# A change to a kernel

A Trainium2 kernel in Tile. Each change is traced through the code before it is run; then its result is given, and at the end why.

## The inputs

From the reference program:

~~~python
D_MODEL = 1024
BATCH = 1
SEQ = 1024
DEPTH = 1
N_BRANCHES = 4
BRANCH_WIDTH = 512
RMS_EPS = 1e-6
S5_GROUP = 16
S5_GROUPS = BRANCH_WIDTH // S5_GROUP
S5_STATE = 64
S5_DT_MIN = 1e-3
S5_DT_MAX = 1e-1
POOL_WINDOWS = (2, 4, 8, 16)
POOL_GROUP = BRANCH_WIDTH // len(POOL_WINDOWS)
SCONV_WIDTH = 3
MLSTM_HEADS = 4
MLSTM_HEAD_DIM = BRANCH_WIDTH // MLSTM_HEADS
MLSTM_CONV_WIDTH = 4
MLSTM_CHUNK = 64
MLSTM_F_BIAS_LO = 3.0
MLSTM_F_BIAS_HI = 6.0
IN_SIZES = (BRANCH_WIDTH, BRANCH_WIDTH,
            BRANCH_WIDTH, BRANCH_WIDTH,
            BRANCH_WIDTH, BRANCH_WIDTH, BRANCH_WIDTH, BRANCH_WIDTH,
            2 * BRANCH_WIDTH, BRANCH_WIDTH, BRANCH_WIDTH, MLSTM_HEADS, MLSTM_HEADS, BRANCH_WIDTH,
            N_BRANCHES * D_MODEL)
N_IN = sum(IN_SIZES)
kernel_name = 'hybrid_s5_pool_sconv_mlstm_gated_parallel'
_first_inputs = setup_inputs
_narrow_inputs = setup_inputs
~~~

The reference program's inputs, by name, type and shape:

~~~text
x: float32 [1, 1024, 1024]
norm_pre_w: float32 [1, 1024]
norm_post_w: float32 [1, 1024]
w_in: float32 [1, 1024, 10760]
s5_A_re: float32 [1, 32, 64]
s5_A_im: float32 [1, 32, 64]
s5_log_dt: float32 [1, 32]
s5_B_re: float32 [1, 32, 64, 16]
s5_B_im: float32 [1, 32, 64, 16]
s5_C_re: float32 [1, 32, 16, 64]
s5_C_im: float32 [1, 32, 16, 64]
s5_D: float32 [1, 512]
s5_w_glu: float32 [1, 512, 512]
pool_w: float32 [1, 4, 128, 128]
pool_scale: float32 [1, 512]
sconv_w: float32 [1, 3, 512]
mlstm_conv_w: float32 [1, 4, 1024]
mlstm_b_i: float32 [1, 4]
mlstm_b_f: float32 [1, 4]
mlstm_norm_w: float32 [1, 512]
w_branch: float32 [1, 4, 512, 1024]
w_out: float32 [1, 1024, 1024]
~~~

## The kernel

This version passes the check below. Parts that the changes do not touch are left out, as marked.

~~~python
import math
from contextlib import ExitStack
import concourse.bass as bass
import concourse.tile as tile
from concourse import mybir
from concourse._compat import with_exitstack
from concourse.masks import make_identity
F32 = mybir.dt.float32
F32R = mybir.dt.float32r
I32 = mybir.dt.int32
AF = mybir.ActivationFunctionType
ALU = mybir.AluOpType
PSUM = bass.MemoryType.PSUM
DRAM = bass.MemoryType.DRAM
P = 128
T = 1024
D = 1024
W = 512
HALF = 512
EPS = 1e-6
C_S5U, C_S5Z, C_PU, C_PZ = 0, 512, 1024, 1536
C_SX, C_SB, C_SC, C_SZ = 2048, 2560, 3072, 3584
C_QK, C_V, C_O, C_IF, C_MZ, C_G = 4096, 5120, 5632, 6144, 6152, 6664
AHEAD = 100
WARM = 14
GATES = tuple((b, d) for b in (3, 0, 1, 2) for d in (0, 2, 4, 6))
EARLY = ((0,), (1,), (2,), (3, 4))
ORDER = (3, 0, 1, 2)
PACE = 2
ML_TICKS = 3
DMA_SCRATCH = 1024
CFG = {"wr": 4, "w": 8, "ws": 3, "u": 3, "g": 12, "m": 4, "mm": 5, "sd": 3, "g2": 17}
MAGIC = 12582912.0
LOG2E = 1.4426950408889634
LN2_HI = 0.693359375
LN2_LO = -2.12194440e-4
TWO_PI = 2.0 * math.pi
# ... lines 38 to 40 left out
ATANH = [1.0 / (2 * k + 1) for k in range(9)]
class Kern:
    def __init__(self, ctx, tc, io):
        self.ctx, self.tc, self.nc, self.io = ctx, tc, tc.nc, io
        self.n = 0
    def nm(self, s):
        self.n += 1
        return f"{s}_{self.n}"
    def setup(self):
        tc, nc, ctx = self.tc, self.nc, self.ctx
        pool = lambda name, bufs=1, **kw: ctx.enter_context(tc.tile_pool(name=name, bufs=bufs, **kw))
        self.const = pool("const")
        self.bp = pool("blk", 14)
        self.wp = Tags(pool("wp"), CFG)
        self.gp = Tags(pool("gp"), CFG)
        self.mmp = pool("mm", CFG["mm"], space=PSUM)
        self.sdp = pool("sd", CFG["sd"], space=PSUM)
        self.dr = pool("dr", 1, space=DRAM)
        self.g2 = None
        self.sides = []
        self.ident = self.const.tile([P, P], F32, name="ident")
        make_identity(nc, self.ident)
        self.tri = self.const.tile([P, P], F32, name="tri")
        nc.gpsimd.memset(self.tri, 1.0)
        nc.gpsimd.affine_select(out=self.tri, in_=self.tri, pattern=[[1, P]], compare_op=ALU.is_ge,
                                fill=0.0, base=0, channel_multiplier=-1)
        warm = self.const.tile([P, 1], F32, name="warm")
        nc.vector.memset(warm, 1.0)
        nc.scalar.activation(out=warm, in_=warm, func=AF.Sqrt)
        d = lambda name, shape: self.dr.tile(shape, F32, name=name)
# ... lines 71 to 76 left out
    def blk(self, shape, dt, name):
        return self.bp.tile(shape, dt, tag="blk", name=self.nm(name))
    def slot(self, name, shape=(P, HALF), dt=F32, two=False):
        if two:
            return self.g2.tile(list(shape), dt, tag="g2", name=self.nm(name))
        return self.gp.tile(list(shape), dt, tag="g", name=self.nm(name))
    def stage(self, name, shape=(P, HALF)):
        return self.gp.tile(list(shape), F32, tag="m", name=self.nm(name))
    def u(self, name, shape=(P, HALF)):
        return self.wp.tile(list(shape), F32, tag="u", name=self.nm(name))
    def bank(self, name, shape=(P, HALF)):
        return self.mmp.tile(list(shape), F32, tag="mm", name=self.nm(name))
    def side(self, shape, name):
        return self.sdp.tile(shape, F32, tag="sd", name=self.nm(name))
    def tick(self, n=1):
        for _ in range(n):
            self.sides = [g for g in self.sides if next(g, self) is not self]
    def drain(self):
        while self.sides:
            self.tick()
    def ahead(self):
        return self.tc.high_priority(AHEAD)
    def split(self, src, hi, lo, hi_eng="act", lo_eng="pool"):
        nc = self.nc
        if hi_eng == "act":
            nc.scalar.activation(out=hi, in_=src, func=AF.Copy)
        else:
            nc.vector.tensor_copy(out=hi, in_=src)
        eng = nc.gpsimd if lo_eng == "pool" else nc.vector
        eng.tensor_tensor(out=lo, in0=src, in1=hi.bitcast(F32), op=ALU.subtract)
    def wsplit(self, src, kt=4):
        hi = self.wp.tile([P, kt, P], F32R, tag="w", name=self.nm("whi"))
        lo = self.wp.tile([P, kt, P], F32R, tag="w", name=self.nm("wlo"))
        self.split(src, hi, lo)
        return hi, lo
    def wraw(self, src, kt=4):
        raw = self.wp.tile([P, kt, P], F32, tag="wr", name=self.nm("raw"))
        self.nc.sync.dma_start(out=raw, in_=src.rearrange("(k p) c -> p k c", p=P))
        return raw
    def wload(self, src, kt=4):
        return self.wsplit(self.wraw(src, kt), kt)
    def mm3(self, out, w, x, kt=4, more=False):
        n, last = 0, 3 * kt - 1
        for a, b in ((w[0], x[0]), (w[0], x[1]), (w[1], x[0])):
            for k in range(kt):
                self.nc.tensor.matmul(out=out, lhsT=a(k), rhs=b(k), start=(n == 0 and not more), stop=(n == last),
                                      skip_group_check=more)
                n += 1
    @staticmethod
    def ks(pair):
        return tuple((lambda k, t=t: t[:, k, :]) for t in pair)
    def strassen(self, c1, c2, dest, func=AF.Copy, left=None, right=None):
        nc = self.nc
        w = self.io["w_in"][0] if left is None else left
        B = right or self.B
        tt = nc.vector.tensor_tensor
        raw = {}
        with self.ahead():
            for k in (1, 2):
                for i, c in ((1, c1), (2, c2)):
                    raw[i, k] = self.wraw(w[(k - 1) * HALF:k * HALF, c:c + P])
        def prod(src, key, name, ps=None):
            with self.ahead():
                wt = self.wsplit(src)
            more = ps is not None
            if not more:
                ps = self.bank(name)
            self.mm3(ps, self.ks(wt), self.ks(B[key]), more=more)
            self.tick()
            return ps
        def put(i, hf, ps, other=None, op=ALU.add):
            with self.ahead():
                out, view = dest(i, hf)
                if other is None:
                    nc.scalar.activation(out=out, in_=view(ps), func=func)
                    return
                a, b = (other, ps) if op == ALU.subtract else (ps, other)
                tt(out=out, in0=view(a), in1=view(b), op=op)
                if func != AF.Copy:
                    nc.scalar.activation(out=out, in_=out, func=func)
        def add(name, a, b):
            with self.ahead():
                t = self.u(name)
                tt(out=t, in0=a, in1=b, op=ALU.add)
            return t
        def s_tile(name, a, b, op):
            with self.ahead():
                t = self.wp.tile([P, 4, P], F32, tag="ws", name=self.nm(name))
                tt(out=t, in0=a, in1=b, op=op)
            return t
        pa = prod(raw[1, 1], "11", "p1")
        with self.ahead():
            p1 = self.u("p1")
            nc.scalar.activation(out=p1, in_=pa, func=AF.Copy)
        s3 = s_tile("s3", raw[1, 1], raw[2, 1], ALU.subtract)
        pc = prod(s3, "t3", "p7")
        s1 = s_tile("s1", raw[2, 1], raw[2, 2], ALU.add)
        s2 = s_tile("s2", s1, raw[1, 1], ALU.subtract)
        u2 = add("u2", prod(s2, "t2", "p6"), p1)
        u3 = add("u3", pc, u2)
        prod(raw[1, 2], "21", "p2", pa)
        put(0, 0, pa)
        pe = prod(s1, "t1", "p5")
        put(1, 1, pe, u3)
        s4 = s_tile("s4", raw[1, 2], s2, ALU.subtract)
        put(1, 0, prod(raw[2, 2], "t4", "p4"), u3, ALU.subtract)
        prod(s4, "22", "p3", pe)
        put(0, 1, pe, u2)
    def rstd(self, pool, ssq, n, inv, tag):
        nc = self.nc
        v = pool.tile([P, n], F32, tag=tag + "v", name=self.nm("rv"))
        r = pool.tile([P, n], F32, tag=tag + "r", name=self.nm("rr"))
        t = pool.tile([P, n], F32, tag=tag + "t", name=self.nm("rt"))
# ... lines 190 to 192 left out
        if n == 1:
            nc.vector.scalar_tensor_tensor(out=t, in0=r, scalar=v, in1=r, op0=ALU.mult, op1=ALU.mult)
        else:
            nc.vector.tensor_tensor(out=t, in0=r, in1=r, op=ALU.mult)
            nc.vector.tensor_tensor(out=t, in0=t, in1=v, op=ALU.mult)
# ... lines 198 to 200 left out
    def phase0(self):
        nc, io = self.nc, self.io
        x, wpre = io["x"], io["norm_pre_w"]
        names = ("11", "12", "21", "22")
        self.B = {n: (self.blk([P, 4, HALF], F32R, "bh" + n), self.blk([P, 4, HALF], F32R, "bl" + n)) for n in names}
        self.wv, self.wo = [], []
        wb = self.blk([P, D], F32, "wpre")
        self.warm_up()
        xs = {}
        def load(t, parts):
            xs[t] = self.blk([P, 2, D], F32, "x")
            n = D // parts
            for i in range(parts):
                nc.sync.dma_start(out=xs[t][:, 0, i * n:(i + 1) * n], in_=x[0, t * P:(t + 1) * P, i * n:(i + 1) * n])
        E = mybir.EngineType
        with self.tc.manual_schedule(engines={E.SP, E.Activation, E.DVE, E.Pool}):
            load(0, 2)
            nc.sync.dma_start(out=wb, in_=wpre.partition_broadcast(P))
            raw = [self.wp.tile([P, HALF], F32, tag="wr" if k < 4 else "ws", name=self.nm("raw")) if k < 7 else self.stage("raw")
                   for k in range(8)]
            hl = []
            for k in range(8):
                two = k < 6
                hl.append((self.slot("o2h", dt=F32R, two=two), self.slot("o2l", dt=F32R, two=two)))
            self.wv = hl
            def fetch(k):
                nc.sync.dma_start(out=raw[k], in_=io["w_in"][0, k * P:(k + 1) * P, C_V:C_V + HALF])
            def hi(k):
                nc.scalar.activation(out=hl[k][0], in_=raw[k], func=AF.Copy)
            def lo(k, eng):
                eng.tensor_tensor(out=hl[k][1], in0=raw[k], in1=hl[k][0].bitcast(F32), op=ALU.subtract)
            ve, po = nc.vector, nc.gpsimd
            for k in range(4):
                fetch(k)
            load(1, 1)
            for k in range(4, 8):
                fetch(k)
            self.norm(0, xs[0], wb)
            for k in range(3):
                hi(k)
# ... lines 241 to 245 left out
            lo(3, ve)
            self.norm(1, xs[1], wb)
            for k in range(4, 8):
                hi(k)
                lo(k, po if k % 2 == 0 else ve)
            self.turn(1, xs[1])
        for t in range(2, 8):
# ... lines 253 to 255 left out
    def warm_up(self):
        nc = self.nc
        z = self.u("z")
        nc.vector.memset(z, 0.0)
        ps = self.bank("warm")
        for _ in range(WARM):
            nc.tensor.matmul(out=ps, lhsT=z[:, 0:P].bitcast(mybir.dt.bfloat16)[:, 0:P], rhs=z.bitcast(mybir.dt.bfloat16)[:, 0:HALF], start=True, stop=True)
    def norm(self, t, xh, wb):
        nc = self.nc
        xt, hn = xh[:, 0, :], xh[:, 1, :]
        ssq = self.const.tile([P, 1], F32, name=self.nm("ssq"))
        if t == 0:
            sq = self.const.tile([P, 2], F32, name="ssq2")
# ... lines 269 to 278 left out
    def turn(self, t, xh):
        nc = self.nc
        hn = xh[:, 1, :]
        for kk in range(2):
            ps = self.side([P, 4, P], "tp")
            for k in range(4):
                c = (kk * 4 + k) * P
                nc.tensor.transpose(out=ps[:, k, :], in_=hn[:, c:c + P], identity=self.ident)
            bh, bl = self.B[f"{kk + 1}{t // 4 + 1}"]
            s = slice((t % 4) * P, (t % 4 + 1) * P)
            nc.scalar.activation(out=bh[:, :, s], in_=ps, func=AF.Copy)
            nc.vector.tensor_tensor(out=bl[:, :, s], in0=ps, in1=bh[:, :, s].bitcast(F32), op=ALU.subtract)
    def wload_o2(self, c0, k, alloc):
        nc = self.nc
        raw = self.wp.tile([P, HALF], F32, tag="wr", name=self.nm("raw"))
        nc.sync.dma_start(out=raw, in_=self.io["w_in"][0, k * P:(k + 1) * P, c0:c0 + HALF])
        hi, lo = alloc("o2h"), alloc("o2l")
        self.split(raw, hi, lo)
        return hi, lo
    def proj_o2(self, ws, t):
        ps = self.bank("o2")
        s = slice((t % 4) * P, (t % 4 + 1) * P)
        hh, hl = ((lambda k, i=i: self.B[f"{k // 4 + 1}{t // 4 + 1}"][i][:, k % 4, s]) for i in range(2))
        n = 0
        for k0 in (0, 4):
            for a, wi in ((hh, 0), (hl, 0), (hh, 1)):
                for k in range(k0, k0 + 4):
                    self.nc.tensor.matmul(out=ps, lhsT=a(k), rhs=ws[k][wi], start=(n == 0), stop=(n == 23))
                    n += 1
        return ps
    def combos(self):
        nc = self.nc
        B = self.B
# ... lines 312 to 317 left out
        for k in range(4):
# ... lines 319 to 332 left out
            for key, t in (("t2", t2), ("t3", t3), ("t1", t1)):
                self.split(t, B[key][0][:, k, :], B[key][1][:, k, :], lo_eng="dve" if key == "t2" else "pool")
            full[k] = t2
        return full
    def combos_last(self, full):
        nc, B = self.nc, self.B
        del B["12"]
        B["t4"] = (self.blk([P, 4, HALF], F32R, "bht4"), self.blk([P, 4, HALF], F32R, "blt4"))
        f = lambda key, i, k: B[key][i][:, k, :].bitcast(F32)
        for k in range(4):
            t = full[k]
            nc.vector.tensor_tensor(out=t, in0=t, in1=f("21", 0, k), op=ALU.subtract)
            nc.vector.tensor_tensor(out=t, in0=t, in1=f("21", 1, k), op=ALU.subtract)
            self.split(t, B["t4"][0][:, k, :], B["t4"][1][:, k, :], lo_eng="dve")
    def load_vectors(self):
        nc, io = self.nc, self.io
        rows = self.const.tile([52, P], F32, name="vrows")
        nc.sync.dma_start(out=rows[0:32, :], in_=io["mlstm_conv_w"][0].rearrange("k (t c) -> (k t) c", c=P))
        nc.sync.dma_start(out=rows[32:44, :], in_=io["sconv_w"][0].rearrange("k (t c) -> (k t) c", c=P))
        nc.sync.dma_start(out=rows[44:48, :], in_=io["pool_scale"][0].rearrange("(t c) -> t c", c=P))
        nc.sync.dma_start(out=rows[48:52, :], in_=io["mlstm_norm_w"][0].rearrange("(t c) -> t c", c=P))
        ps = self.side([P, 512], "vps")
        nc.tensor.transpose(out=ps[:, 0:52], in_=rows, identity=self.ident[0:52, 0:52])
        self.vec = self.const.tile([P, 52], F32, name="vec")
        nc.vector.tensor_copy(out=self.vec, in_=ps[:, 0:52])
    def if_weights(self):
        nc = self.nc
        raw = self.u("ifraw", (P, 8, 8))
        nc.sync.dma_start(out=raw, in_=self.io["w_in"][0, :, C_IF:C_IF + 8].rearrange("(k p) c -> p k c", p=P))
        self.wif = []
        for kk in range(2):
            w = self.wp.tile([P, 4, P], F32R, tag="w", name=f"wif{kk}")
            r = raw[:, kk * 4:kk * 4 + 4, :]
            nc.gpsimd.memset(w.bitcast(F32), 0.0)
            nc.vector.tensor_copy(out=w[:, :, 0:8], in_=r)
            nc.vector.tensor_tensor(out=w[:, :, 8:16], in0=r, in1=w[:, :, 0:8].bitcast(F32), op=ALU.subtract)
            self.wif.append(w)
    def if_proj(self):
        nc = self.nc
        self.ifsb = []
        for hf in range(2):
            ps = self.bank("ifp")
            n = 0
            for i in range(2):
                for k in range(8):
                    nc.tensor.matmul(out=ps, lhsT=self.wif[k // 4][:, k % 4, :], rhs=self.B[f"{k // 4 + 1}{hf + 1}"][i][:, k % 4, :],
                                     start=(n == 0), stop=(n == 15))
                    n += 1
            sb = self.u("ifsb", (16, HALF))
            nc.scalar.activation(out=sb, in_=ps[0:16, :], func=AF.Copy)
            self.ifsb.append(sb)
    def mlstm_gates(self):
        nc, io = self.nc, self.io
        ct = lambda shape, name: self.const.tile(shape, F32, name=name)
        tp = self.side([P, 8, 16], "iftp")
        for c in range(8):
            nc.tensor.transpose(out=tp[:, c, :], in_=self.ifsb[c // 4][:, (c % 4) * P:(c % 4 + 1) * P], identity=self.ident[0:16, 0:16])
        ifs = self.u("ifs", (P, 8, 16))
        nc.vector.tensor_copy(out=ifs, in_=tp)
        bias = ct([P, 8], "ifb")
        nc.sync.dma_start(out=bias[:, 0:4], in_=io["mlstm_b_i"].partition_broadcast(P))
        nc.sync.dma_start(out=bias[:, 4:8], in_=io["mlstm_b_f"].partition_broadcast(P))
        gt = ct([P, 8, 8], "gt")
        nc.vector.tensor_tensor(out=gt, in0=ifs[:, :, 0:8], in1=ifs[:, :, 8:16], op=ALU.add)
        nc.vector.tensor_tensor(out=gt, in0=gt, in1=bias.unsqueeze(1).to_broadcast([P, 8, 8]), op=ALU.add)
        gi, gf = gt[:, :, 0:4], gt[:, :, 4:8]
        na, e, z, z2, q, lf = (ct([P, 8, 4], n) for n in ("na", "le", "lz", "lz2", "lq", "lf"))
        nc.vector.scalar_tensor_tensor(out=na, in0=gf, scalar=-1.0, in1=gf, op0=ALU.mult, op1=ALU.min)
        nc.scalar.activation(out=e, in_=na, func=AF.Exp)
# ... lines 402 to 430 left out
        sm = self.const.tile([4, 16], F32, name="sm")
        nc.vector.memset(sm, 0.0)
        self.mrow, self.srow = (self.dr.tile([4, T], F32, name=n) for n in ("mrow", "srow"))
        smscr = self.dr.tile([4, 16], F32, name="smscr")
        last = lambda t, a, b: cv(t)[:, a:b, P - 1:P]
        prev = None
        for hf in range(2):
# ... lines 438 to 441 left out
            M = self.slot("Mrow", (4, HALF))
# ... lines 443 to 460 left out
        for c in range(8):
            nc.tensor.transpose(out=mps[:, c, :], in_=rows["M", c // 4][:, (c % 4) * P:(c % 4 + 1) * P], identity=self.ident[0:4, 0:4])
        self.enm = ct([P, 8, 4], "enm")
        nc.vector.tensor_tensor(out=self.enm, in0=mps, in1=bt, op=ALU.add)
        nc.scalar.activation(out=self.enm, in_=self.enm, func=AF.Exp, scale=-1.0)
        nc.sync.dma_start(out=smscr, in_=sm)
        smb = ct([P, 4, 16], "smb")
        nc.sync.dma_start(out=smb, in_=smscr.partition_broadcast(P))
        self.dec = ct([P, 4, 8], "dec")
        nc.vector.tensor_tensor(out=self.dec, in0=smb[:, :, 0:8], in1=smb[:, :, 8:16], op=ALU.subtract)
        nc.scalar.activation(out=self.dec, in_=self.dec, func=AF.Exp)
        self.ws = ct([P, 8, 4], "wst")
        nc.vector.tensor_tensor(out=self.ws, in0=self.ap, in1=smb[:, :, 8:16].rearrange("p h c -> p c h"), op=ALU.subtract)
        nc.scalar.activation(out=self.ws, in_=self.ws, func=AF.Exp)
    def qk_pair(self, h):
        nc = self.nc
        xc = {(i, hf): None for i in range(2) for hf in range(2)}
        def dest(i, hf):
            xc[i, hf] = self.slot("xc", (P, HALF + 3), two=True)
            return xc[i, hf][:, 3:HALF + 3], lambda t: t
        self.strassen(C_QK + h * P, C_QK + W + h * P, dest)
        out = []
        for i in range(2):
            ct = i * 4 + h
            w = lambda k: self.vec[:, k * 8 + ct:k * 8 + ct + 1]
            nc.gpsimd.memset(xc[i, 0][:, 0:3], 0.0)
            nc.vector.tensor_copy(out=xc[i, 1][:, 0:3], in_=xc[i, 0][:, HALF:HALF + 3])
            res = []
            for hf in range(2):
                x = xc[i, hf]
                acc = self.slot("cacc", two=True)
                nc.scalar.activation(out=acc, in_=x[:, 0:HALF], func=AF.Copy, scale=w(0))
                for k in range(1, 4):
                    nc.vector.scalar_tensor_tensor(out=acc, in0=x[:, k:k + HALF], scalar=w(k), in1=acc, op0=ALU.mult, op1=ALU.add)
                sg = x[:, 0:HALF]
                nc.scalar.activation(out=sg, in_=acc, func=AF.Sigmoid)
                nc.gpsimd.tensor_tensor(out=acc, in0=acc, in1=sg, op=ALU.mult)
                res.append(acc)
            out.append(res)
        return out
    def mlstm_head(self, h, qT, kT):
        nc = self.nc
        sc = float(P) ** -0.5
        cols = slice(h * P, (h + 1) * P)
        st = {}
        def prep(hf):
            hs_ = slice(hf * HALF, (hf + 1) * HALF)
            cs = slice(hf * 4, hf * 4 + 4)
            E = self.slot("E", (P, 4, P))
            nc.sync.dma_start(out=E.rearrange("p c t -> p (c t)"), in_=self.mrow[h:h + 1, hs_].partition_broadcast(P))
            v1 = self.slot("v", (P, 4, P + 1), two=True)
            nc.sync.dma_start(out=v1[:, :, 0:P], in_=self.vscr[hs_, cols].rearrange("(c p) e -> p c e", p=P))
            nc.gpsimd.memset(v1[:, :, P:P + 1], 1.0)
            qs = self.slot("qs")
            nc.sync.dma_start(out=qs, in_=self.srow[h:h + 1, hs_].partition_broadcast(P))
            nc.gpsimd.tensor_tensor(out=E, in0=self.ap[:, cs, h:h + 1].to_broadcast([P, 4, P]), in1=E, op=ALU.subtract)
            nc.gpsimd.affine_select(out=E, in_=E, pattern=[[0, 4], [1, P]], compare_op=ALU.is_ge, fill=-1e30,
                                    base=0, channel_multiplier=-1)
            nc.scalar.activation(out=E, in_=E, func=AF.Exp)
            st[hf] = dict(E=E, v1=v1, qs=qs, cs=cs, hs_=hs_)
        def scores(hf):
            d = st[hf]
            kp = self.side([P, 4, P], "kp")
            sp = self.side([P, 4, P], "sp")
            for c in range(4):
                s = slice(c * P, (c + 1) * P)
                nc.tensor.transpose(out=kp[:, c, :], in_=kT[hf][:, s], identity=self.ident)
            for c in range(4):
                s = slice(c * P, (c + 1) * P)
                nc.tensor.matmul(out=sp[:, c, :], lhsT=kT[hf][:, s], rhs=qT[hf][:, s], start=True, stop=True)
            d["kw"] = self.slot("kw", (P, 4, P))
            nc.vector.tensor_tensor(out=d["kw"], in0=kp, in1=self.ws[:, d["cs"], h:h + 1].to_broadcast([P, 4, P]), op=ALU.mult)
            nc.vector.scalar_tensor_tensor(out=d["E"], in0=sp, scalar=sc, in1=d["E"], op0=ALU.mult, op1=ALU.mult)
            nc.gpsimd.tensor_tensor(out=d["qs"], in0=qT[hf], in1=d["qs"], op=ALU.mult)
        def states(hf):
            d = st[hf]
            d["C"] = self.slot("Cs", (P, 4, P + 1))
            for c2 in range(2):
                cp = self.side([P, 2, 256], "cp")
                n = 1 if (hf and c2) else 2
                for cc in range(n):
                    cl = c2 * 2 + cc
                    nc.tensor.matmul(out=cp[:, cc, 0:P + 1], lhsT=d["kw"][:, cl, :], rhs=d["v1"][:, cl, :], start=True, stop=True)
                for cc in range(n):
                    c = hf * 4 + c2 * 2 + cc
                    o = d["C"][:, c2 * 2 + cc, :]
                    if c == 0:
                        nc.vector.tensor_copy(out=o, in_=cp[:, cc, 0:P + 1])
                    else:
                        nc.vector.scalar_tensor_tensor(out=o, in0=st["C", c], scalar=self.dec[:, h, c:c + 1], in1=cp[:, cc, 0:P + 1],
                                                       op0=ALU.mult, op1=ALU.add)
                    st["C", c + 1] = o
        def outputs(hf, c2):
            d = st[hf]
            if c2 == 0:
                d["hs"] = self.slot("hs", (P, 4, P), two=True)
                d["o"] = self.slot("o", (P, 4, P), two=True)
                nc.sync.dma_start(out=d["o"], in_=self.oscr[d["hs_"], cols].rearrange("(c p) e -> p c e", p=P))
                d["ssq"] = self.const.tile([P, 4], F32, tag="mssq", bufs=2, name=self.nm("mssq"))
                d["den"] = self.const.tile([P, 4], F32, tag="den", bufs=2, name=self.nm("den"))
            hs, o, ssq, den = d["hs"], d["o"], d["ssq"], d["den"]
            npz = self.side([P, 2, 256], "np")
            for cc in range(2):
                cl = c2 * 2 + cc
                c = hf * 4 + cl
                ov = npz[:, cc, 0:P + 1]
                nc.tensor.matmul(out=ov, lhsT=d["E"][:, cl, :], rhs=d["v1"][:, cl, :], start=True, stop=(c == 0))
                if c > 0:
                    nc.tensor.matmul(out=ov, lhsT=d["qs"][:, cl * P:(cl + 1) * P], rhs=st["C", c], start=False, stop=True)
            dv = den[:, c2 * 2:c2 * 2 + 2]
            d0 = hf * 4 + c2 * 2
            nc.vector.tensor_copy(out=dv.unsqueeze(2), in_=npz[:, :, P:P + 1])
            nc.vector.scalar_tensor_tensor(out=dv, in0=dv, scalar=-1.0, in1=dv, op0=ALU.mult, op1=ALU.max)
            nc.vector.tensor_tensor(out=dv.unsqueeze(2), in0=dv.unsqueeze(2), in1=self.enm[:, d0:d0 + 2, h:h + 1], op=ALU.max)
            nc.vector.reciprocal(out=dv, in_=dv)
            for cc in range(2):
                cl = c2 * 2 + cc
                nc.vector.scalar_tensor_tensor(out=hs[:, cl, :], in0=npz[:, cc, 0:P], scalar=den[:, cl:cl + 1],
                                               in1=o[:, cl, :], op0=ALU.mult, op1=ALU.mult)
                jk = self.const.tile([P, P], F32, tag="jk", bufs=1, name=self.nm("jk"))
                nc.scalar.activation(out=jk, in_=hs[:, cl, :], func=AF.Square, accum_out=ssq[:, cl:cl + 1])
            if c2:
                r = self.rstd(self.const, ssq, 4, 1.0 / P, f"ml{hf}")
                nc.gpsimd.tensor_tensor(out=hs, in0=hs, in1=r.unsqueeze(2).to_broadcast([P, 4, P]), op=ALU.mult)
        def store(hf):
            d = st[hf]
            tp = self.side([P, 4, P], "htp")
            for c in range(4):
                nc.tensor.transpose(out=tp[:, c, :], in_=d["hs"][:, c, :], identity=self.ident)
            y = self.stage("yd")
            nc.scalar.activation(out=y, in_=tp.rearrange("p c t -> p (c t)"), func=AF.Copy, scale=self.vec[:, 48 + h:49 + h])
            nc.sync.dma_start(out=self.yscr[3][cols, d["hs_"]], in_=y)
        prep(0)
        for _ in range(ML_TICKS):
            yield
        scores(0)
        prep(1)
        yield
        states(0)
        yield
        outputs(0, 0)
        yield
        outputs(0, 1)
        scores(1)
# ... lines 605 to 614 left out
    def sconv_xc(self, i):
        nc = self.nc
        t = {}
        def dest(j, hf):
            t[j, hf] = self.slot("sx" if j == 0 else "sc", (P, HALF + 2) if j == 0 else (P, HALF))
            return (t[j, hf][:, 2:HALF + 2] if j == 0 else t[j, hf]), lambda a: a
        self.strassen(C_SX + i * P, C_SC + i * P, dest)
        w = lambda k: self.vec[:, 32 + k * 4 + i:33 + k * 4 + i]
        nc.gpsimd.memset(t[0, 0][:, 0:2], 0.0)
        for hf in range(2):
            x = t[0, hf]
            nc.vector.tensor_tensor(out=x[:, 2:HALF + 2], in0=x[:, 2:HALF + 2], in1=t[1, hf], op=ALU.mult)
        nc.vector.tensor_copy(out=t[0, 1][:, 0:2], in_=t[0, 0][:, HALF:HALF + 2])
        for hf in range(2):
# ... lines 629 to 632 left out
        return t[1, 0], t[1, 1]
    def sconv_bz(self, i, acc):
        nc = self.nc
        t = {}
        def dest(j, hf):
            t[j, hf] = self.slot("sb")
            return t[j, hf], lambda a: a
        self.strassen(C_SB + i * P, C_SZ + i * P, dest)
        for hf in range(2):
# ... lines 642 to 647 left out
    def pool_uz(self, i):
        nc = self.nc
        t = {}
        def dest(j, hf):
            t[j, hf] = self.slot("pu", (P, HALF + 16)) if j == 0 else self.slot("pz")
            return (t[j, hf][:, 16:HALF + 16] if j == 0 else t[j, hf]), lambda a: a
        self.strassen(C_PU + i * P, C_PZ + i * P, dest)
        self.sides.append(self.pool_chain(i, t))
    def pool_chain(self, i, t):
# ... lines 657 to 663 left out
        for hf in range(2):
# ... lines 665 to 672 left out
            if hf == 0:
                hd = self.const.tile([P, 16], F32, tag="phd", name=self.nm("phd"))
# ... lines 675 to 693 left out
    def s5_u(self, i):
        t = {}
        def dest(j, hf):
            t[j, hf] = self.slot("s5u")
            v = lambda a: a.rearrange("p (c t) -> p c t", t=8)
            return t[j, hf].rearrange("p (t c) -> p c t", t=8), v
        self.strassen(C_S5U + i * P, C_S5U + (i + 1) * P, dest)
        for (j, hf), u in t.items():
            self.nc.sync.dma_start(out=self.us5[hf, (i + j) * P:(i + j + 1) * P, :], in_=u)
    def s5_exp(self, pool, x, name, want_m1):
        nc = self.nc
        tl = lambda s: pool.tile([P, 16], F32, tag="e", name=name + s)
        xc, k, r, p, s2, ok = (tl(s) for s in ("xc", "k", "r", "p", "s2", "ok"))
        ki = pool.tile([P, 16], I32, tag="e", name=name + "ki")
# ... lines 708 to 721 left out
        ex = pool.tile([P, 16], F32, name=name + "ex")
# ... lines 723 to 726 left out
        em = pool.tile([P, 16], F32, name=name + "em")
        stt(out=em, in0=s2, scalar=-1.0, in1=p, op0=ALU.add, op1=ALU.add)
        return ex, em
    def cmul(self, eng, orr, oi, ar, ai, br, bi, t):
        tt = eng.tensor_tensor
        tt(out=orr, in0=ar, in1=br, op=ALU.mult)
        tt(out=t, in0=ai, in1=bi, op=ALU.mult)
        tt(out=orr, in0=orr, in1=t, op=ALU.subtract)
        tt(out=oi, in0=ar, in1=bi, op=ALU.mult)
        tt(out=t, in0=ai, in1=br, op=ALU.mult)
        tt(out=oi, in0=oi, in1=t, op=ALU.add)
    def s5_gen(self, sp):
        nc, io = self.nc, self.io
        ts, tt, stt = nc.vector.tensor_scalar, nc.vector.tensor_tensor, nc.vector.scalar_tensor_tensor
        tl = lambda name, shape=(P, 16), dt=F32: sp.tile(list(shape), dt, name="s5" + name)
        te = lambda name: sp.tile([P, 16], F32, tag="e", name="s5" + name)
        prow = sp.tile([16, 3, P], F32, tag="m2", name="s5prow")
# ... lines 744 to 748 left out
        Br, Bi = (sp.tile([P, 16, 16], F32, tag="m2", name="s5" + n) for n in ("Br", "Bi"))
# ... lines 750 to 752 left out
        for nm_, dst in (("s5_C_re", Cr), ("s5_C_im", Ci)):
            cin = sp.tile([P, 4, 2, 64], F32, tag="m2", name=self.nm("cin"))
# ... lines 755 to 767 left out
        for gp in range(2):
            nc.sync.dma_start(out=drow[:, gp, :, 0:16], in_=io["s5_D"][0].rearrange("(b j g p) -> g b j p", j=2, g=2, p=16)[gp])
        dps = self.side([64, 2, 8], "dps")
        for gp in range(2):
# ... lines 772 to 777 left out
        for gp in range(2):
# ... lines 779 to 786 left out
        dt, _ = self.s5_exp(sp, ldt2, "e1", False)
# ... lines 788 to 805 left out
        pwr, pwi = (sp.tile([P, 16, 9], F32, tag="m2", name="s5" + n) for n in ("pwr", "pwi"))
# ... lines 807 to 832 left out
        bt = sp.tile([P, 16, 16], F32, tag="s2", name="s5bt")
        b16 = lambda t: t.unsqueeze(2).to_broadcast([P, 16, 16])
        self.cmul(nc.vector, bbr, bbi, Br, Bi, b16(lr), b16(li), bt)
        pt = sp.tile([P, 16, 4], F32, tag="s1", name="s5pt")
# ... lines 837 to 858 left out
        ci = sp.tile([P, 24], I32, tag="s1", name="s5ci")
        nc.gpsimd.iota(ci[:, 0:8], pattern=[[1, 8]], base=0, channel_multiplier=0)
        nc.gpsimd.iota(ci[:, 8:24], pattern=[[8, 16]], base=0, channel_multiplier=0)
        cf = sp.tile([P, 24], F32, tag="s1", name="s5cf")
        nc.vector.tensor_copy(out=cf, in_=ci)
        ph, p2 = (sp.tile([P, 16, 24], F32, tag="m2", name="s5" + n) for n in ("ph", "p2"))
# ... lines 865 to 880 left out
        J = 2
        usv = [self.us5[hf].rearrange("(g p) (t c) -> (p t) g c", p=16, t=8) for hf in range(2)]
        ysv = self.ys5.rearrange("(g p) (t c) -> g t p c", p=16, t=8)
        s1 = lambda name: sp.tile([P, J, P], F32, tag="s1", name=self.nm(name))
        s2 = lambda name: sp.tile([P, 2, J, P], F32, tag="s2", name=self.nm(name))
        def inputs(b):
            V = sp.tile([P, 2 * J, P], F32, tag="m2", name=self.nm("V"))
            for hf in range(2):
                nc.sync.dma_start(out=V[:, :, hf * 64:hf * 64 + 64], in_=usv[hf][:, b * 2 * J:(b + 1) * 2 * J, :])
            return V
        def in_map(b):
            j = slice(b * J, b * J + J)
            wr, wi, wt = s1("wr"), s1("wi"), s1("wt")
            v4 = lambda t: t.rearrange("q j (p t) -> q j p t", t=8)
            pw = lambda t: t[:, j, 1:9].unsqueeze(2).to_broadcast([P, J, 16, 8])
            bb = lambda t: t[:, j, :].unsqueeze(3).to_broadcast([P, J, 16, 8])
            self.cmul(nc.vector, v4(wr), v4(wi), pw(rvr), pw(rvi), bb(bbr), bb(bbi), v4(wt))
            return wr, wi
        def out_map(b):
            j = slice(b * J, b * J + J)
            car = sp.tile([P, J, 9, 16], F32, tag="car", name=self.nm("car"))
            cai = sp.tile([P, J, 9, 16], F32, tag="cai", name=self.nm("cai"))
            cat = sp.tile([P, J, 9, 16], F32, tag="s2", name=self.nm("cat"))
# ... lines 904 to 913 left out
        V, (wr, wi), (car, cai) = inputs(0), in_map(0), out_map(0)
        for b in range(16 // J):
# ... lines 916 to 921 left out
            Wb = sp.tile([P, J, 2, P], F32, tag="m2", name=self.nm("Wb"))
# ... lines 923 to 925 left out
            Tt = sp.tile([P, 2 * J, P], F32, tag="m2", name=self.nm("T"))
# ... lines 927 to 953 left out
            U, Z = s2("U"), s2("Z")
# ... lines 955 to 964 left out
            X = U
# ... lines 966 to 984 left out
            Y = sp.tile([P, 2 * J, P], F32, tag="m2", name=self.nm("Y"))
# ... lines 986 to 993 left out
    def s5_glu(self):
        nc, io = self.nc, self.io
        for hf in range(2):
# ... lines 997 to 1008 left out
            for m in range(4):
# ... lines 1010 to 1022 left out
                yield
    def put_yz(self, yz, key, src, two):
        hi, lo = self.slot("yzh", dt=F32R, two=two), self.slot("yzl", dt=F32R, two=two)
        self.split(src, hi, lo, lo_eng="dve")
        yz[key] = (hi, lo)
    def load_y(self, bi, i, hf):
        y = self.stage("y")
        self.ld = self.nc.sync.dma_start(out=y, in_=self.yscr[bi][i * P:(i + 1) * P, hf * HALF:(hf + 1) * HALF])
        return y
    def load_yz(self, bi, yz):
        for hf in range(2):
            for i in range(4):
                self.put_yz(yz, (i, hf), self.load_y(bi, i, hf), hf == 1 or bi != ORDER[-1])
# ... lines 1036 to 1038 left out
        def dest(j, hf):
            t[j, hf] = self.slot("z")
            return t[j, hf], lambda a: a
        self.strassen(c0 + i * P, c0 + (i + 1) * P, dest)
        for (j, hf), z in t.items():
# ... lines 1044 to 1050 left out
    def gates(self, bi, d):
        t = {}
        def dest(j, hf):
            t[j, hf] = self.slot("sg")
            return t[j, hf], lambda a: a
        c = C_G + bi * D + d * P
        self.strassen(c, c + P, dest, AF.Sigmoid)
        return t
    def part(self, scr, i, hf):
        return scr[i * P:(i + 1) * P, hf * HALF:(hf + 1) * HALF]
    def keep_gates(self, bi, d):
        for (j, hf), sg in self.gates(bi, d).items():
            self.nc.sync.dma_start(out=self.part(self.gscr[bi], d + j, hf), in_=sg)
    def merge(self, w, yz, bi, d, hf):
        nc = self.nc
        sg = self.slot("sg")
# ... lines 1067 to 1083 left out
    def branch_w(self, bi, d):
        with self.ahead():
            return self.wload(self.io["w_branch"][0, bi, :, d * P:(d + 1) * P])
# ... lines 1087 to 1105 left out
    def out_operands(self):
        nc, w = self.nc, self.io["w_out"]
        self.C = {}
        for kk in range(2):
            for nh in range(2):
                hi, lo = self.C[kk, nh] = tuple(self.blk([P, 4, HALF], F32R, n) for n in ("woh", "wol"))
                for k in range(4):
                    t = self.wp.tile([P, HALF], F32, tag="ws", name=self.nm("wo"))
# ... lines 1114 to 1118 left out
    def final_vectors(self):
        nc, io = self.nc, self.io
        self.pw = []
        for nh in range(2):
            t = self.slot("pw", two=True)
            with self.tc.issue_after(self.ld.ins):
                nc.sync.dma_start(out=t, in_=io["norm_post_w"][:, nh * HALF:(nh + 1) * HALF].partition_broadcast(P))
            self.pw.append(t)
    def final(self, t):
# ... lines 1128 to 1137 left out
        ssq = self.const.tile([P, 2], F32, tag="fssq", bufs=2, name=self.nm("fssq"))
        for nh in range(2):
# ... lines 1140 to 1143 left out
            with self.ahead():
                c.append(self.slot("c"))
                nc.vector.tensor_tensor(out=c[nh], in0=ps, in1=self.pw[nh], op=ALU.mult)
                jk = self.stage("jk")
                nc.scalar.activation(out=jk, in_=ps, func=AF.Square, accum_out=ssq[:, nh:nh + 1])
            self.tick()
        with self.ahead():
            nc.vector.tensor_tensor(out=ssq[:, 0:1], in0=ssq[:, 0:1], in1=ssq[:, 1:2], op=ALU.add)
            r = self.rstd(self.const, ssq[:, 0:1], 1, 1.0 / D, f"p0{t % 2}")
        for nh in range(2):
            nc.vector.scalar_tensor_tensor(out=c[nh], in0=c[nh], scalar=r, in1=x[nh], op0=ALU.mult, op1=ALU.add)
            nc.sync.dma_start(out=io["out"][0, rows, nh * HALF:(nh + 1) * HALF], in_=c[nh])
    def run(self):
        nc, tc = self.nc, self.tc
        self.setup()
        with tc.tile_pool(name="g2a", bufs=CFG["g2"]) as self.g2:
            self.phase0()
            self.load_vectors()
            rc = self.const.tile([P, 16], F32, name="rcnt")
            rci = self.const.tile([P, 16], I32, name="rcnti")
            nc.gpsimd.iota(rci, pattern=[[1, 16]], base=1, channel_multiplier=0)
            nc.vector.tensor_copy(out=rc, in_=rci)
            nc.vector.reciprocal(out=rc, in_=rc)
            self.rcnt = rc
            self.if_weights()
            for t in range(8):
                ps = self.proj_o2(self.wv, t)
                st = self.u("vst")
                nc.vector.tensor_copy(out=st, in_=ps)
                nc.sync.dma_start(out=self.vscr[t * P:(t + 1) * P, :], in_=st)
            self.if_proj()
            def alloc(n):
                if len(self.wo) < 4:
                    return self.wp.tile([P, HALF], F32R, tag="w", name=self.nm(n))
                return self.slot(n, dt=F32R)
            for k in range(8):
                self.wo.append(self.wload_o2(C_O, k, alloc))
            full = self.combos()
            for t in range(8):
                ps = self.proj_o2(self.wo, t)
                st = self.u("ost")
                nc.scalar.activation(out=st, in_=ps, func=AF.Sigmoid)
                nc.sync.dma_start(out=self.oscr[t * P:(t + 1) * P, :], in_=st)
                if t == 0:
                    self.sides.append(self.mlstm_gates())
                self.tick()
            self.combos_last(full)
            between = (lambda: self.s5_u(0), lambda: self.s5_u(2), lambda: None, lambda: None)
            for h in range(4):
                qT, kT = self.qk_pair(h)
                self.sides.append(self.mlstm_head(h, qT, kT))
                between[h]()
                for n in EARLY[h]:
                    self.keep_gates(*GATES[n])
            self.drain()
        with tc.tile_pool(name="sp", bufs=1) as sp0:
            s5 = self.s5_gen(Tags(sp0, S5_BUFS))
            self.sides.append(s5)
            for n in range(EARLY[-1][-1] + 1, len(GATES)):
                self.keep_gates(*GATES[n])
            while any(g is s5 for g in self.sides):
                self.tick()
        with tc.tile_pool(name="g2b", bufs=CFG["g2"]) as self.g2:
            for i in (0, 2):
                self.gate_path(0, C_S5Z, i)
            self.sides.append(self.s5_glu())
            for i in (0, 2):
                self.gate_path(3, C_MZ, i)
            self.drain()
            self.ready |= {0, 3}
            merges = self.merges()
            self.sides.append(merges)
            for i in range(4):
                self.pool_uz(i)
# ... lines 1218 to 1231 left out
class Tags:
    def __init__(self, pool, bufs):
        self.pool, self.bufs = pool, bufs
    def tile(self, shape, dt, name, tag=None):
        if tag is None:
            return self.pool.tile(shape, dt, name=name)
        return self.pool.tile(shape, dt, tag=tag, bufs=self.bufs[tag], name=name)
# ... lines 1239 to 1241 left out
def kernel_body(ctx: ExitStack, tc: tile.TileContext, **io):
    Kern(ctx, tc, io).run()
_INS = ['x', 'norm_pre_w', 'norm_post_w', 'w_in', 's5_A_re', 's5_A_im', 's5_log_dt', 's5_B_re', 's5_B_im',
        's5_C_re', 's5_C_im', 's5_D', 's5_w_glu', 'pool_w', 'pool_scale', 'sconv_w', 'mlstm_conv_w',
        'mlstm_b_i', 'mlstm_b_f', 'mlstm_norm_w', 'w_branch', 'w_out']
def build(nc, shapes):
    import numpy as _np
    io = {}
    for name in _INS:
        shape, dtype = shapes[name]
        io[name] = nc.dram_tensor(f"in_{name}_dram", shape, mybir.dt.from_np(_np.dtype(dtype)), kind="ExternalInput").ap()
    io["out"] = nc.dram_tensor("out_0_dram", (1, T, D), F32, kind="ExternalOutput").ap()
    with tile.TileContext(nc, schedule_with_timeline_sim=True) as tc:
        kernel_body(tc, **io)
def kernel(**inputs):
    import numpy as _np
    import concourse.bacc as _bacc
    from concourse.bass_utils import run_bass_kernel_spmd as _run
    nc = _bacc.Bacc("TRN2", target_bir_lowering=False, num_devices=1, dynamic_dma_scratch_size=DMA_SCRATCH)
    arrays = {f"in_{n}_dram": _np.ascontiguousarray(inputs[n]) for n in _INS}
    build(nc, {n: (inputs[n].shape, inputs[n].dtype) for n in _INS})
    r = _run(nc, [arrays], core_ids=[0])
    return r.results[0]["out_0_dram"]
~~~

## The check

Each version is built for the chip and then run in the instruction-level simulator with its race detector on. The run must end, and the outputs must be finite and agree with the reference within bounds. A version can fail by a data race, a semaphore race, a deadlock, NaN or inf, wrong values, a read of memory that it has not written, or a refusal by the build. The simulator fills memory that was never written with NaN and refuses most reads of bytes that still belong to an earlier tile. Tile gives a tile its slot at its first write; tiles of one tag take their slots in the order in which the code first writes them, while other ready work may be reordered; a deadlock over slots is found when the kernel is built.

## Change 1, to the kernel above

~~~diff
--- before.py
+++ after.py
@@ -27,7 +27,6 @@
 EARLY = ((0,), (1,), (2,), (3, 4))
 ORDER = (3, 0, 1, 2)
 PACE = 2
-ML_TICKS = 3
 DMA_SCRATCH = 1024
 CFG = {"wr": 4, "w": 8, "ws": 3, "u": 3, "g": 12, "m": 4, "mm": 5, "sd": 3, "g2": 17}
 MAGIC = 12582912.0
@@ -80,8 +79,8 @@
         if two:
             return self.g2.tile(list(shape), dt, tag="g2", name=self.nm(name))
         return self.gp.tile(list(shape), dt, tag="g", name=self.nm(name))
-    def stage(self, name, shape=(P, HALF)):
-        return self.gp.tile(list(shape), F32, tag="m", name=self.nm(name))
+    def stage(self, name, shape=(P, HALF), dt=F32):
+        return self.gp.tile(list(shape), dt, tag="m", name=self.nm(name))
     def u(self, name, shape=(P, HALF)):
         return self.wp.tile(list(shape), F32, tag="u", name=self.nm(name))
     def bank(self, name, shape=(P, HALF)):
@@ -206,6 +205,9 @@
         self.wv, self.wo = [], []
         wb = self.blk([P, D], F32, "wpre")
         self.warm_up()
+        wrow = self.blk([1, D], F32, "wrow")
+        ones = self.const.tile([1, P], F32, name="ones")
+        nc.vector.memset(ones, 1.0)
         xs = {}
         def load(t, parts):
             xs[t] = self.blk([P, 2, D], F32, "x")
@@ -214,14 +216,18 @@
                 nc.sync.dma_start(out=xs[t][:, 0, i * n:(i + 1) * n], in_=x[0, t * P:(t + 1) * P, i * n:(i + 1) * n])
         E = mybir.EngineType
         with self.tc.manual_schedule(engines={E.SP, E.Activation, E.DVE, E.Pool}):
+            nc.sync.dma_start(out=wrow, in_=wpre)
             load(0, 2)
-            nc.sync.dma_start(out=wb, in_=wpre.partition_broadcast(P))
-            raw = [self.wp.tile([P, HALF], F32, tag="wr" if k < 4 else "ws", name=self.nm("raw")) if k < 7 else self.stage("raw")
+            for i in range(2):
+                ps = self.bank("wps")
+                nc.tensor.matmul(out=ps, lhsT=ones, rhs=wrow[:, i * HALF:(i + 1) * HALF], start=True, stop=True)
+                nc.vector.tensor_copy(out=wb[:, i * HALF:(i + 1) * HALF], in_=ps)
+            raw = [self.wp.tile([P, HALF], F32, tag="wr" if k < 4 else "ws", name=self.nm("raw")) if k < 7 else self.u("raw")
                    for k in range(8)]
             hl = []
             for k in range(8):
-                two = k < 6
-                hl.append((self.slot("o2h", dt=F32R, two=two), self.slot("o2l", dt=F32R, two=two)))
+                alloc = (lambda n: self.slot(n, dt=F32R, two=True)) if k < 6 else (lambda n: self.stage(n, dt=F32R))
+                hl.append((alloc("o2h"), alloc("o2l")))
             self.wv = hl
             def fetch(k):
                 nc.sync.dma_start(out=raw[k], in_=io["w_in"][0, k * P:(k + 1) * P, C_V:C_V + HALF])
@@ -357,16 +363,13 @@
         nc.vector.tensor_copy(out=self.vec, in_=ps[:, 0:52])
     def if_weights(self):
         nc = self.nc
-        raw = self.u("ifraw", (P, 8, 8))
+        raw = self.const.tile([P, 8, 8], F32, name="ifraw")
         nc.sync.dma_start(out=raw, in_=self.io["w_in"][0, :, C_IF:C_IF + 8].rearrange("(k p) c -> p k c", p=P))
-        self.wif = []
-        for kk in range(2):
-            w = self.wp.tile([P, 4, P], F32R, tag="w", name=f"wif{kk}")
-            r = raw[:, kk * 4:kk * 4 + 4, :]
-            nc.gpsimd.memset(w.bitcast(F32), 0.0)
-            nc.vector.tensor_copy(out=w[:, :, 0:8], in_=r)
-            nc.vector.tensor_tensor(out=w[:, :, 8:16], in0=r, in1=w[:, :, 0:8].bitcast(F32), op=ALU.subtract)
-            self.wif.append(w)
+        self.wif = self.const.tile([P, 8 * 16 + 112], F32R, name="wif")
+        nc.gpsimd.memset(self.wif.bitcast(F32), 0.0)
+        w = self.wif[:, 0:P].rearrange("p (k c) -> p k c", c=16)
+        nc.vector.tensor_copy(out=w[:, :, 0:8], in_=raw)
+        nc.vector.tensor_tensor(out=w[:, :, 8:16], in0=raw, in1=w[:, :, 0:8].bitcast(F32), op=ALU.subtract)
     def if_proj(self):
         nc = self.nc
         self.ifsb = []
@@ -375,7 +378,7 @@
             n = 0
             for i in range(2):
                 for k in range(8):
-                    nc.tensor.matmul(out=ps, lhsT=self.wif[k // 4][:, k % 4, :], rhs=self.B[f"{k // 4 + 1}{hf + 1}"][i][:, k % 4, :],
+                    nc.tensor.matmul(out=ps, lhsT=self.wif[:, k * 16:k * 16 + P], rhs=self.B[f"{k // 4 + 1}{hf + 1}"][i][:, k % 4, :],
                                      start=(n == 0), stop=(n == 15))
                     n += 1
             sb = self.u("ifsb", (16, HALF))
@@ -479,30 +482,35 @@
             xc[i, hf] = self.slot("xc", (P, HALF + 3), two=True)
             return xc[i, hf][:, 3:HALF + 3], lambda t: t
         self.strassen(C_QK + h * P, C_QK + W + h * P, dest)
-        out = []
         for i in range(2):
-            ct = i * 4 + h
-            w = lambda k: self.vec[:, k * 8 + ct:k * 8 + ct + 1]
             nc.gpsimd.memset(xc[i, 0][:, 0:3], 0.0)
             nc.vector.tensor_copy(out=xc[i, 1][:, 0:3], in_=xc[i, 0][:, HALF:HALF + 3])
-            res = []
-            for hf in range(2):
-                x = xc[i, hf]
-                acc = self.slot("cacc", two=True)
-                nc.scalar.activation(out=acc, in_=x[:, 0:HALF], func=AF.Copy, scale=w(0))
-                for k in range(1, 4):
-                    nc.vector.scalar_tensor_tensor(out=acc, in0=x[:, k:k + HALF], scalar=w(k), in1=acc, op0=ALU.mult, op1=ALU.add)
-                sg = x[:, 0:HALF]
-                nc.scalar.activation(out=sg, in_=acc, func=AF.Sigmoid)
-                nc.gpsimd.tensor_tensor(out=acc, in0=acc, in1=sg, op=ALU.mult)
-                res.append(acc)
-            out.append(res)
-        return out
-    def mlstm_head(self, h, qT, kT):
+        return xc
+    def qk_conv(self, h, xc, out, i, hf):
+        nc = self.nc
+        ct = i * 4 + h
+        w = lambda k: self.vec[:, k * 8 + ct:k * 8 + ct + 1]
+        x = xc[i, hf]
+        acc = out[i][hf] = self.slot("cacc", two=True)
+        nc.scalar.activation(out=acc, in_=x[:, 0:HALF], func=AF.Copy, scale=w(0))
+        for k in range(1, 4):
+            nc.vector.scalar_tensor_tensor(out=acc, in0=x[:, k:k + HALF], scalar=w(k), in1=acc, op0=ALU.mult, op1=ALU.add)
+            yield
+        sg = x[:, 0:HALF]
+        nc.scalar.activation(out=sg, in_=acc, func=AF.Sigmoid)
+        nc.gpsimd.tensor_tensor(out=acc, in0=acc, in1=sg, op=ALU.mult)
+    def mlstm_head(self, h, xc):
         nc = self.nc
         sc = float(P) ** -0.5
         cols = slice(h * P, (h + 1) * P)
         st = {}
+        qT, kT = out = {}, {}
+        def conv(hf):
+            pair = [self.qk_conv(h, xc, out, i, hf) for i in range(2)]
+            while pair:
+                pair = [g for g in pair if next(g, self) is not self]
+                if pair:
+                    yield
         def prep(hf):
             hs_ = slice(hf * HALF, (hf + 1) * HALF)
             cs = slice(hf * 4, hf * 4 + 4)
@@ -591,11 +599,11 @@
             nc.scalar.activation(out=y, in_=tp.rearrange("p c t -> p (c t)"), func=AF.Copy, scale=self.vec[:, 48 + h:49 + h])
             nc.sync.dma_start(out=self.yscr[3][cols, d["hs_"]], in_=y)
         prep(0)
-        for _ in range(ML_TICKS):
-            yield
+        yield from conv(0)
+        yield
         scores(0)
         prep(1)
-        yield
+        yield from conv(1)
         states(0)
         yield
         outputs(0, 0)
@@ -1169,7 +1177,7 @@
             for t in range(8):
                 ps = self.proj_o2(self.wv, t)
                 st = self.u("vst")
-                nc.vector.tensor_copy(out=st, in_=ps)
+                nc.scalar.activation(out=st, in_=ps, func=AF.Copy)
                 nc.sync.dma_start(out=self.vscr[t * P:(t + 1) * P, :], in_=st)
             self.if_proj()
             def alloc(n):
@@ -1190,8 +1198,7 @@
             self.combos_last(full)
             between = (lambda: self.s5_u(0), lambda: self.s5_u(2), lambda: None, lambda: None)
             for h in range(4):
-                qT, kT = self.qk_pair(h)
-                self.sides.append(self.mlstm_head(h, qT, kT))
+                self.sides.append(self.mlstm_head(h, self.qk_pair(h)))
                 between[h]()
                 for n in EARLY[h]:
                     self.keep_gates(*GATES[n])
~~~

### Trace

1. Hunks in order.
 - `ML_TICKS` goes. `stage` gains `dt` (tag "m", 4 slots).
 - phase0: new `wrow` [1,D] (tag "blk", 14 slots) and `ones` [1,P] in const. `wb` is filled by two K=1 matmuls into tag "mm" and two VectorE copies instead of a broadcast DMA.
 - `raw[7]` moves from "m" to "u". `hl[6]` and `hl[7]` move from "g" to "m".
 - `ifraw` moves to const. `wif` becomes one const tile [P,240] F32R, read through 128-column windows.
 - `qk_pair` returns `xc`. The convolution moves into the generator `qk_conv`, driven from `mlstm_head`.
 - `vst` is evacuated by ScalarE. The head loop passes `xc`.

2. `wb`: who writes it before `norm(0, xs[0], wb)`? `wrow` is loaded by `nc.sync.dma_start(out=wrow, in_=wpre)`. `norm_post_w[:, ...]` shows two-dimensional norm weights, so [1,1024] meets [1,1024]. `ones` is memset on all 128 columns of its one partition. For i=0 and i=1, `lhsT=ones` (1×128) and `rhs` (1×512) give 128×512 fp32, which is 2 KiB, exactly one bank, with start and stop both set. The copies fill columns 0–511 and 512–1023. Every row becomes 1.0·w, the old value.

3. Could the manual order of SP, Activation, DVE and Pool block on these matmuls? The DVE copy waits for PE; PE waits for `wrow` (first on SP) and for `ones`, memset before the block. PE is not in the manual set, and its only earlier work is the warm-up, fed by a memset that also precedes the block. No edge returns to the copy. "mm" has five slots; warm and two wps need three. No cycle.

4. "blk" slots. First writes go `wrow`, x0, `wb`, x1, then the halves of B and later x tiles. `wrow` is last read by the second matmul. Permanent load at the end of phase0 is B with 8 tiles; `wb` makes 9, leaving 5 for x. While `wrow` lives, only x0, `wb` and x1 can be ahead of the first B tiles. `combos` (partly left out) raises B by t1, t2, t3 to 14, by which time `wrow`, `wb` and the x tiles have had their last read in printed use. Fits.

5. "m" and "u". `hl[6]` and `hl[7]` are four tiles, exactly the four "m" slots, each 2 KiB. They are read last in `proj_o2(self.wv, 7)`. The later printed "m" users are `yd`, `y` and `jk`, all after that loop. `raw[7]` follows `z` in "u" (3 slots), and is released by `lo(7, ...)` before the `vst` tiles need to cycle. `raw[7]` is written by `fetch(7)` before `hi(7)`.

6. `wif`: are windows initialised and right? The memset covers all 240 columns. `w` views columns 0–127 as 8×16: columns 16k..16k+7 hold hi, the next 8 hold lo. The lhsT for k=0 is columns 0–127, for k=3 48–175, for k=7 112–239, the last column of the tile. Output rows 0–15 are the hi and lo products of block k. Rows 16–127 collect other blocks' weights, finite and unread, as only `ps[0:16, :]` is copied. Later `gt` adds rows 0–7 to 8–15 as before. The Pool memset and the DVE writes overlap on one tile, and Tile orders such accesses.

7. Generator mechanics. `qT, kT = out = {}, {}` binds `out[0]` to qT and `out[1]` to kT; `acc = out[i][hf] = ...` fills them. In `conv(0)` each trip advances both i=0 and i=1: trips 1, 2, 3 do taps k=1, 2, 3 and yield; trip 4 does sigmoid and product, both generators return `self`, the list empties. Then one yield, `scores(0)`. `conv(1)` ends before `states(0)`, hence before `scores(1)`. So qT[hf] and kT[hf] exist before each read.

8. Does deferring corrupt the halo? `sg = x[:, 0:HALF]` overwrites part of `xc[i, 0]`, but `xc[i, 1][:, 0:3]` was copied from columns 512–514 inside `qk_pair`, and those columns are outside `sg` anyway. The three taps read x before `sg` is written. ScalarE, VectorE and Pool accesses are tile accesses, ordered by Tile.

9. Does the longer life of xc exhaust "g2" (17 slots)? A strassen ticks 7 times. Head 2 has one gates call, so after 7 steps it is in `conv(1)` with k=3 done. Then `qk_pair(3)` starts: live are two v tiles, two cacc, two xc of half 1, soon hs and o, and 4 new xc: 12. Below 17. Heads 0 and 1 get 14 ticks before the next `qk_pair`.

10. Does the delay overlap heads in "g" (12 slots)? One head peaks at E0, qs0, kw0, E1, qs1, Cs0 = 6. One strassen adds 4 `s5u` or `sg`: 10. The printed generator has 9 yields; its tail is left out in part. The printed sequence gains three yields, while heads 0 and 1 get 14 ticks before the next `qk_pair`, and head 2 gets 7 more inside `qk_pair(3)`, which takes no "g" tile. Head 3's prep follows those 14 ticks. Any residual overlap is then with a head late in its second half, whose printed live set has shrunk. The exact tail cannot be read, so only a residual doubt stays.

11. `vst` by ScalarE: an fp32 PSUM read and an SBUF write, both legal for that engine in the Trainium skill's PSUM page. Consumers are the same DMAs into `vscr`.

12. Space. blk 114688, wr 8192, w 16384, ws 6144, u 6144, g 12·2112=25344, m 8192, g2 17·2080=35360 (2064 padded to a multiple of 32): 220448 bytes. The Trainium skill's SBUF page gives 224 KiB, 229376; the kernel's scratch is 1024. That leaves at most 7904 for const. Printed const tiles, each padded to a multiple of 32 bytes, come to about 5.1 KB, the new ones to 960+256+512=1728, near 6.8 KB. Hidden lines of `mlstm_gates` add to this; the total cannot be completed, and the printed part fits.

13. Weighing. No printed line yields a fault. The riskiest new access is the k=7 window of `wif`, closed by the width `8 * 16 + 112` and the full memset. Remaining risk is const space and, less so, "g" slots around the hidden tail. The forecast is that the version passes.

Verdict before the run: it passes the check (chance of passing: 83 in 100).

### Result

The version produced NaN or inf.

~~~text
NonfiniteError: yscr3_91 has 65536 nan elements, 100%
~~~

## Trying a fix

The message says that 65536 elements of `yscr3_91`, all of those looked at, are NaN; 65536 is 128 × 512, one block of `yscr[3]`. Only `store` in `mlstm_head` is printed writing it; a later block load, likely in `gate_path`, meets memory never written. The change wrote `self.sides.append(self.mlstm_head(h, self.qk_pair(h)))`. Python binds `append` to the current list before evaluating the argument. `qk_pair` runs `strassen`, whose seven `prod` calls each `tick`, and `tick` assigns `self.sides` a new list. The head joins the discarded list, so neither `tick` nor `drain` advances it. The repair can finish `qk_pair` before looking up the list. Splitting the call restores that without altering `tick`. Other printed appends create generators lazily, without ticking.

~~~diff
--- before.py
+++ after.py
@@ -1199,5 +1199,6 @@
             between = (lambda: self.s5_u(0), lambda: self.s5_u(2), lambda: None, lambda: None)
             for h in range(4):
-                self.sides.append(self.mlstm_head(h, self.qk_pair(h)))
+                xc = self.qk_pair(h)
+                self.sides.append(self.mlstm_head(h, xc))
                 between[h]()
                 for n in EARLY[h]:
~~~

Each head now joins the list that `tick` and `drain` advance, so all four run and fill `yscr[3]` before its readers. The new risk is that the heads are emitted for the first time with the deferred convolution: their tiles in "g" and "g2" and small const tiles such as `jk` and `mssq` now count. The printed live sets stay within 12 and 17 slots; const space beside left-out tiles is the main doubt. A pass is likely. Chance of passing: 82 in 100.

The patched version passed the check.

The run confirms that the four heads, once stepped, fill their blocks and that the deferred convolution fits its slots; it was not run on a chip. The patch cures the fault and gives up nothing of the change: it only names `xc` before the append. `load_y` or `gate_path` as the reader rests on left-out lines, as the try's "likely" says. Among the printed appends no other needs mending.

## Why change 1 failed

Rule, from the language: Python evaluates `self.sides.append` before its argument, so the method stays bound to the list held then, whatever the argument assigns to `self.sides`. Before the change these lines were protected by the separate `qT, kT = self.qk_pair(h)`, which finished every tick before the list was looked up.

A chip would be harmed too: by the code, no instruction computes the heads, and the branch would use whatever DRAM held (not run).

The trace in hindsight. Step 7 checked the inside of `mlstm_head` but assumed that something would step it. Step 1 reduced the last hunk to "The head loop passes `xc`", and no step evaluated the changed line in Python's order. Step 9 even counted "A strassen ticks 7 times", which is right, without noticing that every tick rebinds `self.sides`. Setting the printed `tick` beside the changed line would have shown the loss before the run.

Steps 9 and 10 are false as descriptions of the failing version: they count tiles of heads that never execute. They describe the patched version, where the heads run. Step 7's claim that qT and kT exist before each read holds only for a generator that is stepped. Step 13's "No printed line yields a fault" is false. The byte sum in step 12 recounts correctly to 220448.

The riskiest access named, the k=7 window of `wif`, was not the failure.

To carry over. When a change folds a call into the argument of a method called on an attribute, such as `self.sides.append`, check whether that call rebinds the attribute, since the method was bound before the argument ran. For a generator that others must step, check that the list being stepped holds it.
